# PSUM banks and waits of the chunkwise mLSTM state update in the tensor and vector streams

A Trainium2 kernel in raw Bass, reviewed for correctness before it was run.

## The reference

~~~python
import math, functools
import jax, jax.numpy as jnp
from jax import lax
import numpy as np
D_MODEL = 1024
BATCH = 1
SEQ = 1024
DEPTH = 1
CTX_LEN = 256
GRID_W = 64
D_MIX = D_MODEL
MLSTM_HEADS = 4
MLSTM_HEAD_DIM = D_MODEL // 8
D_MLSTM = MLSTM_HEADS * MLSTM_HEAD_DIM
FOURIER_GROUPS = 8
FOURIER_GROUP_DIM = (D_MIX - D_MLSTM) // FOURIER_GROUPS
D_FOURIER = FOURIER_GROUPS * FOURIER_GROUP_DIM
N_DIRS = 2
N_GATE_COLS = N_DIRS * 2 * MLSTM_HEADS
D_IN_PROJ = 4 * D_MLSTM + N_GATE_COLS + D_FOURIER
SPLITS = (2 * D_MLSTM, 3 * D_MLSTM, 4 * D_MLSTM, 4 * D_MLSTM + N_GATE_COLS)
CHUNK = 128
CONV_K = 3
N_EXPERTS = 64
TOP_K = 8
D_EXPERT = D_MODEL // 4
ROUTED_SCALE = 2.5
EXPERT_BLOCK = 128
DEEPNORM_ALPHA = (2.0 * DEPTH) ** 0.25
DEEPNORM_BETA = (8.0 * DEPTH) ** -0.25
LN_EPS = 1e-5
kernel_name = "hybrid_mlstm_fourier_moe_diffusion_block"
def layer_norm(x):
    xf = x.astype(jnp.float32)
    mu = xf.mean(-1, keepdims=True)
    var = jnp.mean(jnp.square(xf - mu), -1, keepdims=True)
    return ((xf - mu) * lax.rsqrt(var + LN_EPS)).astype(x.dtype)
def layer_norm_affine(x, gain, bias):
    return (layer_norm(x) * gain + bias).astype(x.dtype)
def modulate(u, shift, scale):
    return u * (1.0 + scale) + shift
def conv_grid(u, w, b, rows):
    bsz, n, ch = u.shape
    img = u.reshape(bsz, rows, GRID_W, ch)
    out = lax.conv_general_dilated(img, w[:, :, None, :], window_strides=(1, 1), padding="SAME",
                                   dimension_numbers=("NHWC", "HWIO", "NHWC"), feature_group_count=ch)
    return out.reshape(bsz, n, ch) + b
def conv_seq(u, w, b):
    ch = u.shape[-1]
    out = lax.conv_general_dilated(u, w[CONV_K // 2][:, None, :], window_strides=(1,), padding="SAME",
                                   dimension_numbers=("NWC", "WIO", "NWC"), feature_group_count=ch)
    return out + b
def split_heads(u):
    bsz, n, _ = u.shape
    return u.astype(jnp.float32).reshape(bsz, n, MLSTM_HEADS, MLSTM_HEAD_DIM).transpose(0, 2, 1, 3)
def zero_states(bsz):
    c0 = jnp.zeros((bsz, MLSTM_HEADS, MLSTM_HEAD_DIM, MLSTM_HEAD_DIM), jnp.float32)
    n0 = jnp.zeros((bsz, MLSTM_HEADS, MLSTM_HEAD_DIM), jnp.float32)
    m0 = jnp.zeros((bsz, MLSTM_HEADS), jnp.float32)
    return ((c0, n0, m0), (c0, n0, m0))
def mlstm_chunkwise(q, k, v, log_i, log_f, state):
    bsz, nh, n, dh = q.shape
    nc = n // CHUNK
    def to_chunks(t):
        return jnp.moveaxis(t.reshape(bsz, nh, nc, CHUNK, *t.shape[3:]), 2, 0)
    tri = jnp.tril(jnp.ones((CHUNK, CHUNK), dtype=bool))
    def step(carry, inp):
        c_prev, n_prev, m_prev = carry
        qc, kc, vc, li, lf = inp
        b = jnp.cumsum(lf, axis=-1)
        log_d = jnp.where(tri, b[..., :, None] - b[..., None, :] + li[..., None, :], -jnp.inf)
        m_t = jnp.maximum(b + m_prev[..., None], log_d.max(-1))
        d = jnp.exp(log_d - m_t[..., None])
        inter = jnp.exp(b + m_prev[..., None] - m_t)
        s = jnp.einsum("bhtd,bhsd->bhts", qc, kc) * d
        num = jnp.einsum("bhts,bhsd->bhtd", s, vc) + inter[..., None] * jnp.einsum("bhvd,bhtd->bhtv", c_prev, qc)
        den = s.sum(-1) + inter * jnp.einsum("bhd,bhtd->bht", n_prev, qc)
        h = num / jnp.maximum(jnp.abs(den), jnp.exp(-m_t))[..., None]
        b_last = b[..., -1]
        log_w = b_last[..., None] - b + li
        m_new = jnp.maximum(b_last + m_prev, log_w.max(-1))
        w = jnp.exp(log_w - m_new[..., None])
        decay = jnp.exp(b_last + m_prev - m_new)
        c_new = decay[..., None, None] * c_prev + jnp.einsum("bhs,bhsv,bhsd->bhvd", w, vc, kc)
        n_new = decay[..., None] * n_prev + jnp.einsum("bhs,bhsd->bhd", w, kc)
        return (c_new, n_new, m_new), h
    state, h = lax.scan(step, state, (to_chunks(q), to_chunks(k), to_chunks(v), to_chunks(log_i), to_chunks(log_f)))
    return jnp.moveaxis(h, 0, 2).reshape(bsz, nh, n, dh), state
def mixer_heads(stream, shift, scale, w_in, conv_fn, conv_w, conv_b, gate_b, states):
    proj = modulate(layer_norm(stream), shift, scale) @ w_in
    qk_pre, v, o_pre, g, f_in = jnp.split(proj, SPLITS, axis=-1)
    qk = jax.nn.silu(conv_fn(qk_pre, conv_w, conv_b))
    q, k = jnp.split(qk, 2, axis=-1)
    q = split_heads(q)
    k = split_heads(k) * MLSTM_HEAD_DIM ** -0.5
    v = split_heads(v)
    bsz, n, _ = g.shape
    pre = (g.reshape(bsz, n, N_DIRS, 2, MLSTM_HEADS) + gate_b).astype(jnp.float32)
    pre = jnp.transpose(pre, (2, 3, 0, 4, 1))
    log_i = pre[:, 0]
    log_f = jax.nn.log_sigmoid(pre[:, 1])
    h_fwd, st_fwd = mlstm_chunkwise(q, k, v, log_i[0], log_f[0], states[0])
    rev = lambda t: jnp.flip(t, axis=2)
    h_bwd, st_bwd = mlstm_chunkwise(rev(q), rev(k), rev(v), rev(log_i[1]), rev(log_f[1]), states[1])
    return h_fwd + rev(h_bwd), o_pre, f_in, (st_fwd, st_bwd)
def mlstm_readout(h, o_pre, head_g):
    bsz, nh, n, dh = h.shape
    hn = jnp.transpose(layer_norm(h), (0, 2, 1, 3)).reshape(bsz, n, nh * dh)
    return (hn * head_g * jax.nn.sigmoid(o_pre.astype(jnp.float32))).astype(o_pre.dtype)
def fourier_mix(u):
    bsz, n, _ = u.shape
    grp = u.astype(jnp.float32).reshape(bsz, n, FOURIER_GROUPS, FOURIER_GROUP_DIM)
    spec = jnp.fft.fft2(grp, axes=(1, 3), norm="ortho")
    return jnp.real(spec).reshape(bsz, n, D_FOURIER).astype(u.dtype)
def mixer_residual(stream, h_m, o_pre, f_in, gate, head_g, w_out, ln_g, ln_b):
    mix = jnp.concatenate([mlstm_readout(h_m, o_pre, head_g), fourier_mix(f_in)], axis=-1) @ w_out
    return layer_norm_affine(DEEPNORM_ALPHA * stream + gate * mix, ln_g, ln_b)
def moe_ffn(h, w_router, router_bias, w_expert_gu, w_expert_down, w_shared_gu, w_shared_down):
    bsz, n, d = h.shape
    t = h.reshape(bsz * n, d)
    n_tok = t.shape[0]
    n_assign = n_tok * TOP_K
    scores = jax.nn.sigmoid((t @ w_router).astype(jnp.float32))
    _, idx = lax.top_k(scores + router_bias.astype(jnp.float32), TOP_K)
    sel = jnp.take_along_axis(scores, idx, axis=-1)
    gate_w = ROUTED_SCALE * sel / sel.sum(-1, keepdims=True)
    flat_e = idx.reshape(-1)
    order = jnp.argsort(flat_e)
    sorted_e = flat_e[order]
    sizes = jnp.bincount(flat_e, length=N_EXPERTS)
    padded = (sizes + EXPERT_BLOCK - 1) // EXPERT_BLOCK * EXPERT_BLOCK
    start = jnp.cumsum(sizes) - sizes
    pad_end = jnp.cumsum(padded)
    pad_start = pad_end - padded
    dest = pad_start[sorted_e] + jnp.arange(n_assign) - start[sorted_e]
    n_rows = (n_assign + EXPERT_BLOCK - 1) // EXPERT_BLOCK * EXPERT_BLOCK + N_EXPERTS * EXPERT_BLOCK
    n_blocks = n_rows // EXPERT_BLOCK
    row_tok = jnp.zeros((n_rows,), jnp.int32).at[dest].set((order // TOP_K).astype(jnp.int32))
    row_w = jnp.zeros((n_rows,), jnp.float32).at[dest].set(gate_w.reshape(-1)[order])
    block_e = jnp.minimum(jnp.searchsorted(pad_end, jnp.arange(n_blocks) * EXPERT_BLOCK, side="right"), N_EXPERTS - 1)
    xb = t[row_tok].reshape(n_blocks, EXPERT_BLOCK, d)
    def expert_block(args):
        xblk, e = args
        g, u = jnp.split(xblk @ w_expert_gu[e], 2, axis=-1)
        return (jax.nn.silu(g) * u) @ w_expert_down[e]
    yb = lax.map(expert_block, (xb, block_e)).reshape(n_rows, d)
    routed = jax.ops.segment_sum(yb * row_w[:, None].astype(yb.dtype), row_tok, num_segments=n_tok)
    sg, su = jnp.split(t @ w_shared_gu, 2, axis=-1)
    shared = (jax.nn.silu(sg) * su) @ w_shared_down
    return (routed + shared).reshape(bsz, n, d)
def channel_residual(stream, shift, scale, gate, w_router, router_bias, w_expert_gu, w_expert_down,
                     w_shared_gu, w_shared_down, ln_g, ln_b):
    y = moe_ffn(modulate(layer_norm(stream), shift, scale), w_router, router_bias,
                w_expert_gu, w_expert_down, w_shared_gu, w_shared_down)
    return layer_norm_affine(DEEPNORM_ALPHA * stream + gate * y, ln_g, ln_b)
def setup_inputs(seed: int = 0) -> dict:
    key = jax.random.key(seed)
    ks = jax.random.split(key, 24)
    def nrm(k, shape, scale):
        return scale * jax.random.normal(k, shape, jnp.float32)
    f_bias = jnp.linspace(3.0, 6.0, MLSTM_HEADS, dtype=jnp.float32)
    gate_b = jnp.stack([nrm(ks[9], (DEPTH, N_DIRS, MLSTM_HEADS), 0.1),
                        f_bias + nrm(ks[10], (DEPTH, N_DIRS, MLSTM_HEADS), 0.1)], axis=2)
    return {
        "x": nrm(ks[0], (BATCH, SEQ, D_MODEL), 1.0),
        "c": nrm(ks[1], (BATCH, D_MODEL), 1.0),
        "ctx": nrm(ks[2], (BATCH, CTX_LEN, D_MODEL), 1.0),
        "c_ctx": nrm(ks[3], (D_MODEL,), 1.0),
        "w_ada": nrm(ks[4], (DEPTH, D_MODEL, 6 * D_MODEL), 0.5 * D_MODEL ** -0.5),
        "b_ada": nrm(ks[5], (DEPTH, 6 * D_MODEL), 0.02),
        "w_in": nrm(ks[6], (DEPTH, D_MODEL, D_IN_PROJ), D_MODEL ** -0.5),
        "conv_w": nrm(ks[7], (DEPTH, CONV_K, CONV_K, 2 * D_MLSTM), 1.0 / CONV_K),
        "conv_b": nrm(ks[8], (DEPTH, 2 * D_MLSTM), 0.02),
        "gate_b": gate_b,
        "head_g": 1.0 + nrm(ks[11], (DEPTH, D_MLSTM), 0.02),
        "w_out": nrm(ks[12], (DEPTH, D_MIX, D_MODEL), DEEPNORM_BETA * D_MIX ** -0.5),
        "ln1_g": 1.0 + nrm(ks[13], (DEPTH, D_MODEL), 0.02),
        "ln1_b": nrm(ks[14], (DEPTH, D_MODEL), 0.02),
        "w_router": nrm(ks[15], (DEPTH, D_MODEL, N_EXPERTS), D_MODEL ** -0.5),
        "router_bias": nrm(ks[16], (DEPTH, N_EXPERTS), 0.01),
        "w_expert_gu": nrm(ks[17], (DEPTH, N_EXPERTS, D_MODEL, 2 * D_EXPERT), D_MODEL ** -0.5),
        "w_expert_down": nrm(ks[18], (DEPTH, N_EXPERTS, D_EXPERT, D_MODEL), DEEPNORM_BETA * D_EXPERT ** -0.5),
        "w_shared_gu": nrm(ks[19], (DEPTH, D_MODEL, 2 * D_EXPERT), D_MODEL ** -0.5),
        "w_shared_down": nrm(ks[20], (DEPTH, D_EXPERT, D_MODEL), DEEPNORM_BETA * D_EXPERT ** -0.5),
        "ln2_g": 1.0 + nrm(ks[21], (DEPTH, D_MODEL), 0.02),
        "ln2_b": nrm(ks[22], (DEPTH, D_MODEL), 0.02),
    }
def reference(x, c, ctx, c_ctx, w_ada, b_ada, w_in, conv_w, conv_b, gate_b, head_g, w_out, ln1_g, ln1_b,
              w_router, router_bias, w_expert_gu, w_expert_down, w_shared_gu, w_shared_down, ln2_g, ln2_b):
    rows = x.shape[1] // GRID_W
    latent_conv = functools.partial(conv_grid, rows=rows)
    for l in range(DEPTH):
        mod_x = [m[:, None, :] for m in jnp.split(jax.nn.silu(c) @ w_ada[l] + b_ada[l], 6, axis=-1)]
        mod_c = jnp.split(jax.nn.silu(c_ctx) @ w_ada[l] + b_ada[l], 6, axis=-1)
        h_c, o_c, f_c, ctx_states = mixer_heads(ctx, mod_c[0], mod_c[1], w_in[l], conv_seq, conv_w[l], conv_b[l],
                                                gate_b[l], zero_states(ctx.shape[0]))
        h_x, o_x, f_x, _ = mixer_heads(x, mod_x[0], mod_x[1], w_in[l], latent_conv, conv_w[l], conv_b[l],
                                       gate_b[l], ctx_states)
        x = mixer_residual(x, h_x, o_x, f_x, mod_x[2], head_g[l], w_out[l], ln1_g[l], ln1_b[l])
        x = channel_residual(x, mod_x[3], mod_x[4], mod_x[5], w_router[l], router_bias[l], w_expert_gu[l],
                             w_expert_down[l], w_shared_gu[l], w_shared_down[l], ln2_g[l], ln2_b[l])
        if l + 1 < DEPTH:
            ctx = mixer_residual(ctx, h_c, o_c, f_c, mod_c[2], head_g[l], w_out[l], ln1_g[l], ln1_b[l])
            ctx = channel_residual(ctx, mod_c[3], mod_c[4], mod_c[5], w_router[l], router_bias[l], w_expert_gu[l],
                                   w_expert_down[l], w_shared_gu[l], w_shared_down[l], ln2_g[l], ln2_b[l])
    return x
_drawn_inputs = setup_inputs
def setup_inputs(seed=0):
    import zlib
    import numpy as np
    out = dict(_drawn_inputs(seed))
    spreads = {}
    factors = {'ctx': 7.257,
     'c_ctx': 5.605,
     'conv_b': 8.0,
     'head_g': 33.219,
     'ln2_g': 7.511,
     'ln2_b': 7.771}
    for name, (base, spread) in spreads.items():
        noise = np.random.default_rng([zlib.crc32(name.encode()), seed]).standard_normal(out[name].shape)
        drawn = base * np.exp(spread * noise) if base else spread * noise
        out[name] = __import__('jax').numpy.asarray(drawn.astype(out[name].dtype))
    for name, factor in factors.items():
        out[name] = (out[name] * factor).astype(out[name].dtype)
    return out
~~~

## The kernel before

This version passed the check below.

Parts that the change does not touch are left out, as marked.

~~~python
from contextlib import ExitStack
import numpy as np
import concourse.bass as bass
from concourse import mybir
P = 128
D = 1024
KT = D // P
SEQ = 1024
CTX = 256
NTC = CTX // P
NTX = SEQ // P
NT = NTC + NTX
HEADS = 4
DH = 128
DM = HEADS * DH
DF = 512
VW = DH + 1
NE = 64
TOPK = 8
DE = 256
XW = D + NE
MAXB = P
NBUF = 2
WE = KT * 2 * DE + (DE // P) * D
ALPHA = 2.0 ** 0.25
EPS = 1e-5
KSCALE = DH ** -0.5
ROUTED = 2.5
BIG = 1e30
NEV = SEQ // 4 + 1
NOD = SEQ // 4
GW = 66
RP = 32 + HEADS
GP = 96 + HEADS
CHUNKS = tuple([("key", h) for h in range(4)] + [("query", h) for h in range(4)] + [("value", 0), ("gate", 0)]
               + [("value", h) for h in range(1, 4)] + [("out", h) for h in range(4)])
NCH = len(CHUNKS)
GH = 18
ALU = mybir.AluOpType
ACT = mybir.ActivationFunctionType
AX = mybir.AxisListType.X
# ... lines 42 to 45 left out
C_ID, C_MF, C_MB, C_ONE, C_LT, C_IOTA = (i * P for i in range(6))
C_HALF = C_IOTA + P
C_TOK = C_HALF + 16
C_P = C_TOK + 64
C_CD = C_P + 7
C_END = C_CD + 256
ARENA = 48192
def constant_tiles():
# ... lines 54 to 74 left out
    od = 2 * np.pi * (np.outer(n, 2 * np.arange(NOD) + 1) % SEQ) / SEQ
    half = np.where(n == SEQ // 4, 0.5, 1.0)[:, None]
    dft = np.zeros((SEQ // 4 + 1, 2 * NEV + 2 * NOD), np.float32)
    dft[:, 0:NEV] = half * np.cos(ev)
    dft[:, NEV:2 * NEV] = np.sin(ev)
    dft[:, 2 * NEV:2 * NEV + NOD] = np.cos(od)
    dft[0:SEQ // 4, 2 * NEV + NOD:] = (half * np.sin(od))[1:]
    return c, np.ascontiguousarray(dft)
def projection_chunks(w_in):
# ... lines 84 to 95 left out
def build(nc, a, out):
    ctx = ExitStack()
    with ctx:
        def sb(name, cols, dt=F32, parts=P):
            return ctx.enter_context(nc.sbuf_tensor(name, [parts, cols], dt))
        sems = {}
        def sem(name):
            if name not in sems:
                sems[name] = ctx.enter_context(nc.semaphore(name))
# ... lines 105 to 128 left out
        COL = sb("COL", NT * 24)
        dgl = sb("dgl", NT * 8)
        DEC = sb("DEC", NT * 8)
# ... lines 132 to 146 left out
        psum = ctx.enter_context(nc.psum_tensor("psum", [P, 8 * 512], F32))
# ... lines 148 to 161 left out
        FOLDS = [at(C0 + o, 1025) for o in (6144, 7172, 14600, 16920)]
        half_sum = at(C0 + 15628, 513)
        FOLD_AT = (0, 257, 513, 769)
        G = [at(C0 + o, 2048).rearrange("p (c s n) -> p c s n", c=4, s=4) for o in (4096, 17948)]
        GX = arena[0:1, C0 + 8200:C0 + 8712].rearrange("p (c n) -> p c n", c=4)
        CSW = 2 * NEV + 2 * NOD
        CS = at(C0 + 12288, 2 * CSW).rearrange("p (j n) -> p j n", j=2)
        CSX = arena[0:1, C0 + 12288 + 2 * CSW:C0 + 12288 + 2 * CSW + NEV]
# ... lines 170 to 184 left out
        V = at(C0 + 11264, NT * 4 * VW).rearrange("p (t h n) -> p t h n", t=NT, h=4)
        vT = at(C0 + 16424, 512)
        oT = [at(C0 + 9216 + 512 * i, 512) for i in range(4)]
        O = at(B0 + NT * 4 * VW, 4096).rearrange("p (h n) -> p h n", h=4)
        NR = NT * P
# ... lines 190 to 193 left out
        colsA, colsB = row(1)[0:GP], row(2)[0:RP]
        kM = at(A0, 5120).rearrange("p (t n) -> p t n", t=NT)
        H = at(A0 + 5120, 4096).rearrange("p (t n) -> p t n", t=NTX)
        qI = at(A0 + 9216, 1024).rearrange("p (b n) -> p b n", b=2)
        HB = B0
        Dt = at(HB, 1024).rearrange("p (b n) -> p b n", b=2)
        vw = at(HB + 1024, 1032).rearrange("p (b h n) -> p b h n", b=2, h=4)
        Cst = at(HB + 2056, 1032).rearrange("p (b h n) -> p b h n", b=2, h=4)
        bcast = [at(D0 + 1024 * i, 1024).rearrange("p (v h n) -> p v h n", v=2, h=4) for i in range(3)]
        logd = at(D0 + 3072, 1024).rearrange("p (b h n) -> p b h n", b=2, h=4)
# ... lines 204 to 213 left out
        KB = 2 * WE + 1024
        sc, bs, rp, wt, sl = (at(KB + i * 512, 512) for i in range(5))
        KC = KB + 8 * 512
# ... lines 217 to 228 left out
        NOH = 3
# ... lines 230 to 237 left out
        T_WORD, T_X, T_PAIR = 0, P + 2, 2 * P + 2
# ... lines 239 to 251 left out
        MX = 4 * WE + 2 * XW
# ... lines 253 to 270 left out
        YBANKS = (psum[:, 2 * 512:4 * 512], psY, psum[:, 0:1024])
        x1_dram = nc.dram_tensor("x1_rows", [SEQ, D], F32, kind="Internal").ap()
        t_dram = nc.dram_tensor("t_rows", [SEQ, XW], F32, kind="Internal").ap()
        o_dram = nc.dram_tensor("output_gates", [P, 4 * SEQ], F32, kind="Internal").ap()
        y_dram = nc.dram_tensor("sum_rows", [SEQ, D], F32, kind="Internal").ap()
        spare = nc.dram_tensor("spare_rows", [NBUF, D], F32, kind="Internal").ap()
        grow = nc.dram_tensor("modulation_rows", [4, D], F32, kind="Internal").ap()
        job_rows = nc.dram_tensor("job_rows", [2, NT, 2 * HEADS * P], F32, kind="Internal").ap()
        def cols(t, o, n):
            return t[:, o:o + n] if isinstance(o, int) else t[:, bass.ds(o, n)]
        def word_of(engine, b):
            return engine.value_load(cols(tbl, b, 1), min_val=0, max_val=NE * P - 1)
        def fields(w):
            return (w >> 6) & 1, w & 63
        def pair_of(engine, i):
            w = engine.value_load(cols(tbl, i + T_PAIR, 1), min_val=0, max_val=(1 << 23) - 1)
            o1 = w & 63
            o2 = o1 + ((w >> 9) & 1)
            o3 = o2 + ((w >> 10) & 1)
            return ((w >> 6) & 1, o1), ((w >> 7) & 1, o2), ((w >> 8) & 1, o3), (w >> 11) & 63, (w >> 17) & 63
        def drows(w, n0, n1):
            return w.rearrange("(p k) n -> p k n", k=8)[:, :, n0:n1]
        def tiles_of(s):
            return (s, NTC - 1 - s) if s < NTC else (s, NTC + NT - 1 - s)
        STREAM = [(i, kind, h, part) for i, (kind, h) in enumerate(CHUNKS) for part in range(2 if kind in ("query", "out") else 3)]
        ENDS = [1 + max(q for q, job in enumerate(STREAM) if job[0] == i) for i in range(NCH)]
        NSTREAM = len(STREAM)
        NCONV = 8
        FIRST_GATE = next(q for q, job in enumerate(STREAM) if job[1] == "gate")
        FIRST_OUT = next(q for q, job in enumerate(STREAM) if job[1] == "out")
        VALUES = [q for q, job in enumerate(STREAM) if job[1] == "value"]
        NVAL = len(VALUES)
        HIGH_X, HIGH_C, HIGH_W = 0, 9, 10
        PART_TILES = ((NTC, 4), (NTC + 4, 4), (0, NTC))
        KBANKS = (3, 0)
        JOBS = [(s, d, tiles_of(s)[d]) for s in range(NT) for d in range(2)]
        NJ = len(JOBS)
        def weight_split(i):
            return HIGH_W + i + 1 if i else HIGH_C
        MASK_READY, WT_READY, SLOTS_READY, EB_READY, IDX_READY = range(1, 6)
        FIRSTX = 2 * NTC
        HTILES = [t - NTC for s, d, t in JOBS[FIRSTX + NTX:]]
        PIECES = [(m, h) for m in (2, 3, 4, 5) for h in range(2)]
        ROWBANKS = ((6, 7), (0, 1), (2, 3), (6, 7))
        SUM_BEHIND = (2, 4, 5, 7)
        XG = [t // 2 for t in range(NT)]
        YG = [0, 1, 2, 2, 3, 3, 3, 3]
        GATEPARTS = [(CTX, CTX + 512, 512), (CTX + 512, CTX, 512), (0, 0, CTX)]
        PROJ = [psN, psY, psX] + [psY if j % 2 else psN for j in range(3, NTX)]
        MIXBANKS = (0, 7)
        GROUPS = [(0, 2), (2, 4), (6, 4)]
        AB_DONE_0, FOURIER_MM_0, QK_DONE_0 = 8, 17, 33
        QTMP_READY_0, CV_EVAC_0 = 8, 16
        MOD_READY_0, MROW_READY_0, QTMP_USED_0, CONV_DONE_0 = 2, 3, 7, 15
        ROWS_ZERO, RF_READY, COLA_READY, W_READY, E_READY, I_READY, RM_READY, DGL_READY, COLS_READY = range(24, 33)
        TT_EVAC_0, SC_READY_0 = 0, 8
        POS_DONE_0 = 0
        MODC_MM_0, ROW_MM_0 = 2, 3
        block = ctx.enter_context(nc.Block())
        S = sem
        @block.sync
        def _(sp):
            sp.dma_start(ccol[:, :], a["cc"]).then_inc(S("c_in"), 16)
            for m in range(2):
                sp.dma_start(rows01[m], a["b_ada"][0:1, m * D:(m + 1) * D].to_broadcast([2, D])).then_inc(S("b_in"), 16)
            def load_x(tiles):
                for t in tiles:
                    sp.dma_start(xin[t], a["toks"][P * t:P * t + P, :]).then_inc(S(f"tile_in{XG[t]}"), 16)
            def load_ada(m, h):
                sp.dma_start(ada[m][:, 4 * h:4 * h + 4, :], drows(a["w_ada"], m * D, (m + 1) * D)[:, 4 * h:4 * h + 4, :]).then_inc(S(f"ada_in{2 * m + h}"), 16)
            load_ada(0, 0)
            load_x(range(2))
            load_ada(0, 1)
            sp.dma_start(cst[:, :], a["const"]).then_inc(S("const_in"), 16)
            load_x(range(2, 4))
            load_ada(1, 0)
            load_x(range(4, 6))
            load_ada(1, 1)
            load_x(range(6, 10))
            def load_piece(i):
                m, h = PIECES[i]
                if i >= 2:
                    sp.wait_ge(S("piece_used"), i - 1)
                sp.dma_start(piece[i % 2], drows(a["w_ada"], m * D, (m + 1) * D)[:, 4 * h:4 * h + 4, :]).then_inc(S(f"piece_in{i % 2}"), 16)
            sp.dma_start(wf, drows(a["w_f"], 0, DF)).then_inc(S("wf_in"), 16)
            load_piece(0)
            sp.wait_ge(S("ada_mm"), 2)
            for g in range(3):
                sp.dma_start(mrows[g], a["b_ada"][0:1, (g + 2) * D:(g + 3) * D]).then_inc(S("brow_in"), 16)
            sp.dma_start(CS, a["dft"][0:2 * P, :].rearrange("(j p) n -> p j n", p=P)).then_inc(S("cs_in"), 16)
            sp.dma_start(CSX, a["dft"][2 * P:2 * P + 1, 0:NEV]).then_inc(S("cs_in"), 16)
            sp.wait_ge(S("tr_done"), 24)
# ... lines 363 to 416 left out
            sp.wait_ge(S("N_done"), 16)
            sp.wait_ge(S("C_half"), 2 * NJ)
            sp.wait_ge(S("mrow_out"), 32)
            sp.dma_start(g1B, grow[0:1, :].to_broadcast([P, D])).then_inc(S("rows1_in"), 16)
# ... lines 421 to 512 left out
        def _(pool):
# ... lines 514 to 527 left out
            pool.wait_ge(S("front_dve"), QTMP_USED_0 + 8)
            pool.memset(V[:, :, :, DH:VW], 1.0).then_inc(S("pool_filled"), 1)
            pool.wait_ge(S("pool_filled"), 3)
            pool.wait_ge(S("v_evac"), NVAL)
# ... lines 532 to 551 left out
            for q, (s, d, t) in enumerate(JOBS):
                if FIRSTX <= q + 1 < NJ:
                    log_decay(q + 1 - FIRSTX)
                if q >= 2:
                    pool.wait_ge(S("U_half"), 2 * (q - 1))
                c0 = s * 24 + 8 + 4 * d
                pool.tensor_tensor(vw[:, q % 2], V[:, t], COL[:, c0:c0 + 4].unsqueeze(2).to_broadcast([P, 4, VW]), ALU.mult).then_inc(S("vw_ready"), 1)
            for g in range(NTX // 2):
                head_rstd(g)
# ... lines 561 to 621 left out
        def _(act):
# ... lines 623 to 758 left out
            for t in range(NT):
                act.wait_ge(S("okm_mm"), t + 1)
                act.mul(kM[:, t], bank(KBANKS[t % 2]), KSCALE).then_inc(S("kM_evac"), 1)
            act.wait_ge(S("front_dve"), COLS_READY)
            for x in range(16):
# ... lines 764 to 915 left out
        def _(pe):
# ... lines 917 to 952 left out
            for i in range(8):
# ... lines 954 to 959 left out
                if i in SUM_BEHIND:
# ... lines 961 to 964 left out
                    for h2 in range(2):
                        ins = mm(bank(ROWBANKS[g][h2])[0:1, :], ones[:, 0:1], wsum[g % 2][:, 512 * h2:512 * h2 + 512], start=True, stop=True)
                    ins.then_inc(S("ada_mm"), 1)
            pe.wait_ge(S("front_dve"), MROW_READY_0 + 3)
            for c in range(4):
                pe.wait_ge(S("folded"), c + 1)
                for j in range(2):
                    if c >= 2:
                        pe.wait_ge(S("ab_dve") if j else S("ab_act"), c - 1)
                    for g in range(4):
                        o = FOLD_AT[g] + P * j
                        ins = mm(bank(2 * (c % 2) + j)[:, P * g:P * g + P], FOLDS[c][:, o:o + P], cst[:, C_CD + P * (g % 2):C_CD + P * (g % 2) + P], start=True, stop=True)
                    ins.then_inc(S("front_mm"), 1)
            pe.wait_ge(S("front_evac"), 8)
            for c in range(4):
                ins = mm(bank(4)[0:1, P * c:P * c + P], FOLDS[c][:, 2 * P:2 * P + 1], cst[:, C_CD:C_CD + P], start=True, stop=True)
            ins.then_inc(S("front_mm"), 1)
            pe.wait_ge(S("ab_act"), 4)
            pe.wait_ge(S("ab_dve"), 4)
            pe.wait_ge(S("cs_in"), 32)
            for c in range(4):
# ... lines 986 to 990 left out
                for g in range(4):
# ... lines 992 to 997 left out
                    if g == 0:
                        ins = mm(y, GX[:, c], CSX, start=False, stop=True)
                    ins.then_inc(S("front_mm"), 1)
            def row_columns():
# ... lines 1002 to 1010 left out
                pe.wait_ge(S("front_dve"), DGL_READY)
                mm(bank(7)[:, RP * NT:RP * NT + NT * 8], cst[0:RP, C_ONE:C_ONE + P], dgl[0:RP, :], start=True, stop=True).then_inc(S("rows_mm"), 1)
            def value_transposes(v):
                i, kind, h, part = STREAM[VALUES[v]]
# ... lines 1015 to 1025 left out
                if q == 2:
                    pe.wait_ge(S("front_low"), HIGH_C + 2)
                if q >= 4:
                    pe.wait_ge(S("front_evac"), CV_EVAC_0 + q - 3)
                if 0 <= q - 4 - FIRST_GATE < 3:
                    pe.wait_ge(S("gates_read"), q - 4 - FIRST_GATE + 1)
                n, o = (512, CTX + 512 * part) if part < 2 else (CTX, 0)
                for k in range(8):
                    wh, wl = (w[i % 2][:, P * k:P * k + P] for w in (wq_high, wq_low))
                    uh = u_high[:, k, o - CTX:o - CTX + n] if part < 2 else uc_high[:, k]
                    mm(bank(q % 4)[:, 0:n], wh, uh, start=(k == 0), stop=False)
                    mm(bank(q % 4)[:, 0:n], wh, u_low[:, k, o:o + n], start=False, stop=False)
                    ins = mm(bank(q % 4)[:, 0:n], wl, uh, start=False, stop=(k == 7))
                ins.then_inc(S("front_mm"), 1)
                if q - 1 in VALUES:
                    value_transposes(VALUES.index(q - 1))
                if (kind, h, part) == ("out", 1, 1):
                    row_columns()
            pe.wait_ge(S("silu_done"), 8)
            pe.wait_ge(S("siluc_done"), 4)
            pe.wait_ge(S("front_evac"), CV_EVAC_0 + NSTREAM - 2)
            for t in range(NT):
                if t >= 2:
                    pe.wait_ge(S("kM_evac"), t - 1)
                for h in range(4):
                    src = kTc[:, h, P * t:P * t + P] if t < NTC else qkT[:, 4 + h, P * (t - NTC):P * (t - NTC) + P]
                    ins = pe.transpose(bank(KBANKS[t % 2])[:, P * h:P * h + P], src, ident)
                ins.then_inc(S("okm_mm"), 1)
            pe.wait_ge(S("front_dve"), COLS_READY)
            pe.wait_ge(S("kM_evac"), NT)
            pe.wait_ge(S("v_evac"), NVAL)
            pe.wait_ge(S("pool_filled"), 3)
            pe.wait_ge(S("front_evac"), CV_EVAC_0 + NSTREAM)
            def scores(x):
                s, d, t = JOBS[x + FIRSTX]
                c = t - NTC
                if x >= 2:
                    pe.wait_ge(S("P_ready"), x - 1)
                for h in range(4):
                    ins = mm(bank(x % 2)[:, P * h:P * h + P], qkT[:, 4 + h, P * c:P * c + P], qkT[:, h, P * c:P * c + P], start=True, stop=True)
                ins.then_inc(S("SD_done"), 1)
            def update(q, half, b):
                s, d, t = JOBS[q]
                for i in range(2):
                    h = 2 * half + i
                    ins = mm(bank(b)[:, 256 * i:256 * i + VW], kM[:, t, P * h:P * h + P], vw[:, q % 2, h], start=True, stop=True)
                ins.then_inc(S("U_half"), 1)
                return ins
            for q, (s, d, t) in enumerate(JOBS):
                x = q - FIRSTX
                if 0 <= x + 1 < 16:
                    scores(x + 1)
                pe.wait_ge(S("vw_ready"), q + 1)
                if q >= 1:
                    pe.wait_ge(S("C_half"), 2 * q)
                update(q, 0, 7)
                update(q, 1, 6)
                if x >= 0:
                    pe.wait_ge(S("qI_ready"), x + 1)
                if x >= 0:
                    pe.wait_ge(S("P_ready"), x + 1)
                    if x >= 1:
                        pe.wait_ge(S("h_read"), x)
                    for h in range(4):
                        o = psN[:, 512 * (h // 2) + 256 * (h % 2):512 * (h // 2) + 256 * (h % 2) + VW]
                        mm(o, Dt[:, x % 2, P * h:P * h + P], V[:, t, h], start=True, stop=False)
                        ins = mm(o, qI[:, x % 2, P * h:P * h + P], Cst[:, d, h], start=False, stop=True)
                    ins.then_inc(S("N_done"), 1)
            def project(j, ks):
                for h in range(2):
                    o = PROJ[j][:, 512 * h:512 * h + 512]
                    for k in ks:
                        ins = mm(o, mixT[:, k, P * j:P * j + P], wout[:, k, 512 * h:512 * h + 512], start=(k == 4), stop=(k == 3))
                return ins
            pe.wait_ge(S("woutf_in"), 16)
            pe.wait_ge(S("P_ready"), 16)
            project(2, range(4, 8))
            pe.wait_ge(S("C_half"), 2 * len(JOBS))
            project(1, range(4, 8))
            def head_transposes(n_):
                j = HTILES[n_]
                pe.wait_ge(S("h_normed"), n_ + 1)
                if n_ >= 2:
                    pe.wait_ge(S("mix_dve"), n_ - 1)
                for h in range(4):
                    ins = pe.transpose(bank(MIXBANKS[n_ % 2])[:, P * h:P * h + P], H[:, j, P * h:P * h + P], ident)
                ins.then_inc(S("mixt_done"), 1)
            head_transposes(0)
            head_transposes(1)
            pe.wait_ge(S("h_read"), 16)
            project(0, range(4, 8))
            for n_ in range(2, NTX):
                head_transposes(n_)
            pe.wait_ge(S("mix_dve"), NTX)
            pe.wait_ge(S("wout_in"), 16)
            def t_transposes(i):
                pe.wait_ge(S("ln_ready"), i + 1)
                if i >= 1:
                    pe.wait_ge(S("mlp_evac"), TT_EVAC_0 + i)
                else:
                    pe.wait_ge(S("y_read"), 3)
                for k in range(8):
                    ins = pe.transpose(bank(k // 4)[:, P * (k % 4):P * (k % 4) + P], lnt[:, i % 2, k::8], ident)
                ins.then_inc(S("tt_done"), 1)
            for j in range(NTX):
                if j >= 3:
                    pe.wait_ge(S("y_read"), j - 1)
                    project(j, range(4, 8))
                project(j, range(4)).then_inc(S("proj_done"), 1)
                if j == 3:
                    t_transposes(0)
                if j >= 3:
                    t_transposes(j - 2)
            def shared_gu(j):
                pe.wait_ge(S("t_low"), j + 1)
                if j < 2:
                    pe.wait_ge(S("y_read"), NTX - 1)
                for k in range(8):
# ... lines 1144 to 1177 left out
            def slots_of(j):
                pe.wait_ge(S("onehot_ready"), j + 1)
                for k in range(TOPK):
                    ins = mm(bank(2)[:, 0:P], oneP[:, j % NOH, k], oneB[:, j % NOH, k], start=(j == 0 and k == 0), stop=(j == NTX - 1 and k == TOPK - 1), skip_group_check=True)
                ins.then_inc(S("onehot_used"), 1)
            pe.wait_ge(S("ws_in"), 48)
# ... lines 1184 to 1196 left out
            below = bank(0).rearrange("p (j e) -> p j e", j=8)
            mm(below, lt_r, mkv, start=True, stop=True)
            for i in range(NTX - 1):
                mm(below[:, i + 1:], ones_r, mkv[:, i].unsqueeze(1).to_broadcast([P, NTX - 1 - i, NE]), start=False, stop=True, skip_group_check=True)
            pe.wait_ge(S("mask_sum"), 1)
            mm(bank(1)[:, 0:NE], ones_r, mask_sum, start=True, stop=True).then_inc(S("route_mm"), 1)
            shared_turn(1)
            shared_down(0)
# ... lines 1205 to 1209 left out
            pe.wait_ge(S("route_step"), EB_READY)
            mm(bank(1)[0:1, 0:P], ebc, ident, start=True, stop=True)
            mm(bank(1)[0:1, P:2 * P], xid, ident, start=True, stop=True).then_inc(S("route_mm"), 1)
            slots_of(0)
            shared_down(2)
# ... lines 1215 to 1296 left out
            def add_first(j):
# ... lines 1298 to 1306 left out
                for h, y in enumerate(result(j)):
                    o = slice(512 * h, 512 * h + 512)
                    if by_pe:
                        mm(y, alphaI, x1_in[j][:, o], start=True, stop=False)
                    mm(y, hot[:, 0, j], zh[0][:, o], start=not by_pe, stop=False)
                    mm(y, hot[:, 0, j], zl[0][:, o], start=False, stop=False)
            def add_rest(j):
# ... lines 1314 to 1320 left out
                for h, y in enumerate(result(j)):
                    ins = mm(y, ident, yres[j][:, 512 * h:512 * h + 512], start=False, stop=True)
                ins.then_inc(S("y_acc"), 1)
            add_first(0)
# ... lines 1325 to 1332 left out
        def _(dve):
            n = {"c": 0}
            def link(ins):
                n["c"] += 1
                ins.then_inc(S("dve_step"), 1)
                dve.wait_ge(S("dve_step"), n["c"])
            tt, ts, stt = dve.tensor_tensor, dve.tensor_scalar, dve.scalar_tensor_tensor
            def moments(x, o, done, st=stats):
                dve.bn_stats(st[:, 0:6], x[:, 0:512])
# ... lines 1342 to 1356 left out
            def modulation_rows(v):
                dve.wait_ge(S("b_in"), 32)
                dve.wait_ge(S("ada_mm"), v + 1)
                for h in range(2):
                    r01 = rows01[v][:, 512 * h:512 * h + 512]
                    ins = stt(r01, r01, float(v), bank(4 + 2 * v + h)[0:2, :], ALU.add, ALU.add)
                ins.then_inc(S("front_dve"), 1)
            for t in range(NT - 2):
# ... lines 1365 to 1380 left out
            def weigh_rows(i):
                g, half = i // 2, i % 2
                acc = wsum[g % 2]
                dve.wait_ge(S(f"piece_in{i % 2}"), 16 * (i // 2 + 1))
                if half:
                    dve.wait_ge(S("piece_used"), i)
                elif g >= 2:
                    dve.wait_ge(S("ada_mm"), ROW_MM_0 + g - 1)
                for kc in range(4):
                    c = silc[:, 2 * (4 * half + kc):2 * (4 * half + kc) + 1]
                    src = piece[i % 2][:, kc, :]
                    ins = stt(acc, src, c, acc, ALU.mult, ALU.add) if half or kc else ts(acc, src, c, None, ALU.mult)
                    if kc < 3:
                        link(ins)
                ins.then_inc(S("piece_used"), 1)
            def modulation_row(g):
                dve.wait_ge(S("brow_in"), 64)
                dve.wait_ge(S("ada_mm"), ROW_MM_0 + g + 1)
                for h in range(2):
                    o = mrows[g][:, 512 * h:512 * h + 512]
                    ins = stt(o, o, 1.0 if g == 2 else 0.0, bank(ROWBANKS[g][h])[0:1, :], ALU.add, ALU.add)
                ins.then_inc(S("front_dve"), 1)
            dve.wait_ge(S("sil_ready"), 1)
# ... lines 1404 to 1461 left out
            for i, (kind, h) in enumerate(CHUNKS[0:NCONV]):
# ... lines 1463 to 1465 left out
                for n_, tap in enumerate((0, 1, 2, 3, 5, 6, 7, 8)):
                    src = cbuf[i % 2][:, tap // 3:tap // 3 + 16, tap % 3:tap % 3 + 64]
                    ins = stt(acc, src, convw[:, 9 * c + tap:9 * c + tap + 1], acc, ALU.mult, ALU.add)
                    if n_ < 7 or kind == "key":
                        link(ins)
                    if n_ == 3:
                        weight_low(i + 2)
                if kind == "key":
                    for tap in (0, 2):
                        ins = stt(caccc[i % 2], cbufc[:, tap:tap + 256], convw[:, 9 * c + 3 + tap:9 * c + 4 + tap], caccc[i % 2], ALU.mult, ALU.add)
                        if tap == 0:
                            link(ins)
# ... lines 1478 to 1495 left out
            dve.wait_ge(S("rl_step"), 3)
            link(stt(Rl, Rf, 0.0, Rl, ALU.min, ALU.subtract))
            for s in range(NT):
                ins = dve.tensor_tensor_scan(Rb[:, P * s:P * s + P], Rl[:, P * s:P * s + P], zrow[0:RP, :], 0.0, ALU.add, ALU.add)
# ... lines 1500 to 1512 left out
            tt(v3(Rw), v3(Ra), v3(Rm)[:, :, P - 1:P].to_broadcast([RP, NT, P]), ALU.subtract).then_inc(S("front_dve"), 1)
            stt(Re, Rb, -1.0, Rm, ALU.mult, ALU.subtract).then_inc(S("front_dve"), 1)
            dve.wait_ge(S("front_dve"), E_READY)
            tt(v3(Ri), mprev[0:RP, 0:NT].unsqueeze(2).to_broadcast([RP, NT, P]), v3(Rm), ALU.subtract).then_inc(S("front_dve"), 1)
# ... lines 1517 to 1546 left out
            dve.wait_ge(S("okm_mm"), 1)
            link(dve.memset(Cst.rearrange("p b h n -> p (b h n)"), 0.0))
            dve.wait_ge(S("front_dve"), COLS_READY)
            def weigh(x):
                dve.wait_ge(S("SD_done"), x + 1)
                dve.wait_ge(S("D_ready"), x + 1)
                stt(Dt[:, x % 2], bank(x % 2), KSCALE, Dt[:, x % 2], ALU.mult, ALU.mult).then_inc(S("P_ready"), 1)
            def head_stats(g):
                for n_ in (2 * g, 2 * g + 1):
                    j = HTILES[n_]
                    if n_:
                        dve.wait_ge(S("hmv_ready"), n_)
                    for h in range(4):
                        ins = dve.bn_stats(hst[:, 6 * h:6 * h + 6], H[:, j, P * h:P * h + P])
                    link(ins)
                    for h in range(4):
                        ins = dve.bn_aggr(hmv[:, n_, h], hst[:, 6 * h:6 * h + 6])
                    ins.then_inc(S("hmv_ready"), 1)
            def gated(n_):
                j = HTILES[n_]
                dve.wait_ge(S("mixt_done"), n_ + 1)
                tt(mixT[:, 0:4, P * j:P * j + P], bank(MIXBANKS[n_ % 2]).rearrange("p (h n) -> p h n", h=4), O[:, :, P * j:P * j + P], ALU.mult).then_inc(S("mix_dve"), 1)
            def inter(x):
                s, d, t = JOBS[x + FIRSTX]
                dve.wait_ge(S(f"job_in{x % 3}"), 16 * (x // 3 + 1))
                if x >= 2:
                    dve.wait_ge(S("N_done"), x - 1)
                ri = bcast[x % 3][:, 0]
                c = t - NTC
                tt(qI[:, x % 2].rearrange("p (h n) -> p h n", h=4), qkT[:, 0:4, P * c:P * c + P],
                   ri[:, :, ::-1] if d else ri, ALU.mult).then_inc(S("qI_ready"), 1)
            for q, (s, d, t) in enumerate(JOBS):
                x = q - FIRSTX
                if 0 <= x + 1 < 16:
                    inter(x + 1)
                if 0 <= x + 1 < 16:
                    weigh(x + 1)
                if q == NJ - 1:
                    dve.wait_ge(S("h_read"), 15)
                    head_stats(0)
                if x >= 0:
                    dve.wait_ge(S("N_done"), x + 1)
                dve.wait_ge(S("U_half"), 2 * q + 2)
                for half in (1, 0):
                    for i in range(2):
                        h = 2 * half + i
                        dc = DEC[:, 8 * s + 4 * d + h:8 * s + 4 * d + h + 1]
                        ins = stt(Cst[:, d, h], Cst[:, d, h], dc, bank(6 if half else 7)[:, 256 * i:256 * i + VW], ALU.mult, ALU.add)
                    ins.then_inc(S("C_half"), 1)
                if x >= 0:
                    c = t - NTC
                    num = psN.rearrange("p (b i n) -> p b i n", b=2, i=2)
                    den4 = den[:, :].rearrange("p (b i) -> p b i", b=2)
                    c0 = s * 24 + 16 + 4 * d
                    e4 = COL[:, c0:c0 + 4].rearrange("p (b i) -> p b i", b=2)
                    link(stt(den4, num[:, :, :, DH], -1.0, e4, ALU.mult, ALU.max))
                    link(tt(den4, num[:, :, :, DH], den4, ALU.max))
                    link(dve.reciprocal(rec[:, :], den[:, :]))
                    r4 = rec[:, :].rearrange("p (b i) -> p b i", b=2).unsqueeze(3).to_broadcast([P, 2, 2, DH])
                    if s - NTC < 4:
                        ins = tt(H[:, c].rearrange("p (b i n) -> p b i n", b=2, i=2), num[:, :, :, 0:DH], r4, ALU.mult)
                    else:
                        for h in range(4):
                            hh = H[:, c, P * h:P * h + P]
                            ins = stt(hh, num[:, h // 2, h % 2, 0:DH], rec[:, h:h + 1], hh, ALU.mult, ALU.add)
                    ins.then_inc(S("h_read"), 1)
            dve.wait_ge(S("h_read"), 16)
            head_stats(1)
            head_stats(2)
            dve.wait_ge(S("o_in"), 16)
            gated(0)
            gated(1)
            head_stats(3)
            for n_ in range(2, NTX):
                gated(n_)
            dve.wait_ge(S("rows1_in"), 80)
            dve.wait_ge(S("mixt_done"), NTX)
            def residual(j):
                y = ytmp[:, j % 2]
                dve.wait_ge(S("proj_done"), j + 1)
                tt(y, PROJ[j], g1B, ALU.mult).then_inc(S("y_read"), 1)
                dve.wait_ge(S("y_read"), j + 1)
                dve.wait_ge(S(f"xres_in{j % 2}"), 16 * (j // 2 + 1))
                stt(y, xres[:, j % 2], ALPHA, y, ALU.mult, ALU.add).then_inc(S("res_used"), 1)
                dve.wait_ge(S("res_used"), j + 1)
                moments(y, mvj[:, j % 2], "y_mv")
            def first_norm(j):
                y = ytmp[:, j % 2]
                dve.wait_ge(S("y_rstd"), j + 1)
                link(stt(y, y, mvj[:, j % 2, 0:1], lg1, ALU.subtract, ALU.mult))
                if j >= 2:
                    dve.wait_ge(S(f"x1_out{j % 2}"), 16 * (j // 2))
                link(stt(x1[:, j % 2], y, rstd[:, j % 2:j % 2 + 1], lb1, ALU.mult, ALU.add))
                moments(x1[:, j % 2], mvk[:, j % 2], "x1_mv", hst[:, 0:12])
            def second_norm(j):
                dve.wait_ge(S("x1_rstd"), j + 1)
                if j >= 2:
                    dve.wait_ge(S(f"t_out{j % 2}"), 16 * (j // 2))
                    dve.wait_ge(S("tt_done"), j - 1)
                link(stt(lnt[:, j % 2], x1[:, j % 2], mvk[:, j % 2, 0:1], sc2B, ALU.subtract, ALU.mult))
                stt(lnt[:, j % 2], lnt[:, j % 2], rstd[:, 2 + j % 2:3 + j % 2], sh2B, ALU.mult, ALU.add).then_inc(S("ln_ready"), 1)
            def shared_gu_low(c):
                dve.wait_ge(S("ws_hi"), c + 1)
# ... lines 1650 to 1752 left out
            def table_words():
                link(dve.tensor_tensor_scan(ordinal, first, zrow[0:1, :], 0.0, ALU.add, ALU.add))
                link(ts(more_come, ordinal, nfill[0:1, NE - 1:NE], None, ALU.is_lt))
                link(tt(first, first, more_come, ALU.mult))
                link(stt(more_come, first, 64.0, ordinal, ALU.mult, ALU.add))
                link(stt(more_come, expert, 128.0, more_come, ALU.mult, ALU.add))
                link(ts(tbl[:, T_WORD:T_WORD + P], more_come, -1.0, None, ALU.add))
                link(dve.memset(tbl[:, P:P + 2], 0))
            def table_pairs():
                half = P // 2
                pair = more_come[:, 0:half]
                one = slice(1, P, 2)
                link(stt(pair, first[:, one], 64.0, ordinal[:, one], ALU.mult, ALU.add))
                link(stt(pair, ordinal[:, one], -512.0, pair, ALU.mult, ALU.add))
                for row, weight in ((first, 128.0), (ordinal, -512.0)):
                    link(stt(pair[:, 0:half - 1], row[:, 2:P:2], weight, pair[:, 0:half - 1], ALU.mult, ALU.add))
                    link(stt(pair[:, 0:half - 1], row[:, 3:P:2], 2.0 * abs(weight), pair[:, 0:half - 1], ALU.mult, ALU.add))
                link(stt(pair[:, 0:half - 1], expert[:, 3:P:2], 2048.0, pair[:, 0:half - 1], ALU.mult, ALU.add))
                link(stt(pair[:, 0:half - 2], expert[:, 4:P:2], 131072.0, pair[:, 0:half - 2], ALU.mult, ALU.add))
                link(ts(tbl[:, T_PAIR:T_PAIR + half], pair, -1.0, None, ALU.add))
                dve.sem_inc(S("table_ready"), 1)
            def onehots(j):
# ... lines 1775 to 1806 left out
            link(dve.memset(idxT[:, P:P + 3], SEQ))
            stt(idxT[:, 0:P], bank(2)[:, 0:P], -1.0, Ttmp, ALU.add, ALU.add).then_inc(S("route_step"), 1)
            dve.wait_ge(S("route_step"), IDX_READY)
            dve.sem_inc(S("table_ready"), 1)
# ... lines 1811 to 1832 left out
            def h_rows(b, p):
                dve.wait_ge(S("m_xb"), b + 1)
                dve.wait_ge(S("m_sg"), b + 1)
                stt(hx[:, p], bank(3 + p)[:, DE:2 * DE], gcol[:, p:p + 1], sg[:, p], ALU.mult, ALU.mult).then_inc(S("m_hx"), 1)
            w_low(0, 0, range(4))
            dve.wait_ge(S("sdown_done"), NTX)
# ... lines 1839 to 1876 left out
            def finish(i):
                y = YBANKS[i % 3]
                dve.wait_ge(S("y_mv"), NTX + i + 1)
                stt(yres[i], y, ymean[:, i:i + 1], lg2, ALU.add, ALU.mult).then_inc(S("y_used"), 1)
                dve.wait_ge(S("y_used"), i + 1)
                dve.wait_ge(S("y_rstd"), NTX + i + 1)
                stt(yres[i], yres[i], rstd[:, i:i + 1], lb2, ALU.mult, ALU.add).then_inc(S("out_ready"), 1)
            z_low(0)
            dve.wait_ge(S("block_done"), 2 * rest + 3)
            tt(z_full[1], psum[:, 0:1024], g2B, ALU.mult).then_inc(S("z_ready"), 1)
            z_low(1)
            for j in range(NTX):
# ... lines 1889 to 1892 left out
                else:
# ... lines 1894 to 1896 left out
                    if j == 6:
                        dve.wait_ge(S("tail_in"), 48)
                    stt(y, x1_in[j], ALPHA, y, ALU.mult, ALU.add).then_inc(S("y_ready"), 1)
                if j >= 2:
                    finish(j - 2)
            finish(NTX - 2)
            finish(NTX - 1)
def kernel(**inputs):
# ... lines 1905 to 1936 left out
    for name, v in arrays.items():
        v = np.ascontiguousarray(v)
        feed[f"in_{name}"] = v
        aps[name] = nc.dram_tensor(f"in_{name}", v.shape, F32, kind="ExternalInput").ap()
    out = nc.dram_tensor("out_0", (SEQ, D), F32, kind="ExternalOutput").ap()
# ... lines 1942 to 1945 left out
~~~

## The change

The change double-buffers the PSUM output of the per-job state update in the bidirectional mLSTM recurrence. Even jobs write banks 2 and 5 and odd jobs write banks 7 and 6, so TensorE can compute the update of job q while VectorE is still folding job q-1 into `Cst`. TensorE's wait on `C_half` is relaxed by one job to match. One wait is added before the early output projection that takes over one of the newly used banks.

~~~diff
--- before.py
+++ after.py
@@ -317,8 +317,9 @@
         YG = [0, 1, 2, 2, 3, 3, 3, 3]
         GATEPARTS = [(CTX, CTX + 512, 512), (CTX + 512, CTX, 512), (0, 0, CTX)]
         PROJ = [psN, psY, psX] + [psY if j % 2 else psN for j in range(3, NTX)]
         MIXBANKS = (0, 7)
+        UBANKS = ((2, 5), (7, 6))
         GROUPS = [(0, 2), (2, 4), (6, 4)]
         AB_DONE_0, FOURIER_MM_0, QK_DONE_0 = 8, 17, 33
         QTMP_READY_0, CV_EVAC_0 = 8, 16
         MOD_READY_0, MROW_READY_0, QTMP_USED_0, CONV_DONE_0 = 2, 3, 7, 15
@@ -1063,24 +1064,24 @@
                     pe.wait_ge(S("P_ready"), x - 1)
                 for h in range(4):
                     ins = mm(bank(x % 2)[:, P * h:P * h + P], qkT[:, 4 + h, P * c:P * c + P], qkT[:, h, P * c:P * c + P], start=True, stop=True)
                 ins.then_inc(S("SD_done"), 1)
-            def update(q, half, b):
+            def update(q, half):
                 s, d, t = JOBS[q]
                 for i in range(2):
                     h = 2 * half + i
-                    ins = mm(bank(b)[:, 256 * i:256 * i + VW], kM[:, t, P * h:P * h + P], vw[:, q % 2, h], start=True, stop=True)
+                    ins = mm(bank(UBANKS[q % 2][half])[:, 256 * i:256 * i + VW], kM[:, t, P * h:P * h + P], vw[:, q % 2, h], start=True, stop=True)
                 ins.then_inc(S("U_half"), 1)
                 return ins
             for q, (s, d, t) in enumerate(JOBS):
                 x = q - FIRSTX
                 if 0 <= x + 1 < 16:
                     scores(x + 1)
                 pe.wait_ge(S("vw_ready"), q + 1)
-                if q >= 1:
-                    pe.wait_ge(S("C_half"), 2 * q)
-                update(q, 0, 7)
-                update(q, 1, 6)
+                if q >= 2:
+                    pe.wait_ge(S("C_half"), 2 * (q - 1))
+                update(q, 0)
+                update(q, 1)
                 if x >= 0:
                     pe.wait_ge(S("qI_ready"), x + 1)
                 if x >= 0:
                     pe.wait_ge(S("P_ready"), x + 1)
@@ -1098,8 +1099,9 @@
                         ins = mm(o, mixT[:, k, P * j:P * j + P], wout[:, k, 512 * h:512 * h + 512], start=(k == 4), stop=(k == 3))
                 return ins
             pe.wait_ge(S("woutf_in"), 16)
             pe.wait_ge(S("P_ready"), 16)
+            pe.wait_ge(S("C_half"), 2 * (NJ - 1))
             project(2, range(4, 8))
             pe.wait_ge(S("C_half"), 2 * len(JOBS))
             project(1, range(4, 8))
             def head_transposes(n_):
@@ -1590,9 +1592,9 @@
                 for half in (1, 0):
                     for i in range(2):
                         h = 2 * half + i
                         dc = DEC[:, 8 * s + 4 * d + h:8 * s + 4 * d + h + 1]
-                        ins = stt(Cst[:, d, h], Cst[:, d, h], dc, bank(6 if half else 7)[:, 256 * i:256 * i + VW], ALU.mult, ALU.add)
+                        ins = stt(Cst[:, d, h], Cst[:, d, h], dc, bank(UBANKS[q % 2][half])[:, 256 * i:256 * i + VW], ALU.mult, ALU.add)
                     ins.then_inc(S("C_half"), 1)
                 if x >= 0:
                     c = t - NTC
                     num = psN.rearrange("p (b i n) -> p b i n", b=2, i=2)
~~~

## The check

The check is the build for the chip, then a run in the instruction-level simulator with its race detector on. The run must end, and the outputs must be finite and agree with the reference within bounds. The ways it can end:

A. it passes
B. a data race: two accesses to the same memory (SBUF, PSUM or DRAM) that nothing orders, a PSUM bank conflict among them
C. a semaphore race: a wait that different increments can meet, or an increment or clear that is not ordered with a wait and can change what the wait sees
D. deadlock or hang: instructions wait on each other for ever, whether the build finds the cycle, the simulator stops, or the run times out
E. NaN or inf turns up in an output or on the way
F. wrong values: finite, but they differ from the reference by more than the check allows
G. a read of memory that was never written or still holds another tile's data, or an access out of bounds
H. the build refuses the kernel: no space, an operand or instruction that the hardware rules do not allow, or a check of the builder such as low-precision accumulation
I. the chip stops the program with an error

## The review, before the run

**Bank map.** The definitions of `psN`, `psX` and `psY` are not shown, so they have to be inferred.
- Scores use banks 0 and 1, and `MIXBANKS` is 0 and 7.
- `t_transposes(0)` waits `y_read` 3 before writing banks 0 and 1, so `PROJ[2]` = `psX` holds bank 1. It must avoid bank 0, which gives banks 1–2.
- `project(1)` waited for every `C_half` and must avoid bank 7, so `psY` is 5–6.
- That leaves 3–4 for `psN`, and makes banks 2 and 5 the two idle ones during the recurrence.

**First use of banks 2 and 5 (q = 0).**
- The stream has 12+8+3+3+9+8 = 43 parts in banks q % 4. Part 42 is the last in bank 2.
- `pe.wait_ge(S("front_evac"), CV_EVAC_0 + NSTREAM)` covers it.
- Bank 5 may have held Fourier results, value transposes or row columns. `v_evac` NVAL and `front_dve` COLS_READY both stand before the loop. Those evacuations are in omitted lines, so this place deserves the least trust. The same waits already protected banks 6 and 7.

**Reuse of an update bank.** `update(q)` overwrites what job q-2 left. `C_half` rises by two per job, so `2 * (q - 1)` means jobs 0..q-2 have been read. For q = 2 the wait is 2, which is job 0 complete. Jobs 0 and 1 need no wait because they use different pairs.

**PSUM collision.** The Trainium skill's PSUM page says two engines on one bank and quadrant collide even on disjoint columns. PE writing job q and VectorE reading job q-1 now use disjoint pairs, (2,5) against (7,6). The reader of job q waits `U_half` 2q+2, after both halves. Scores (0, 1) and `psN` (3, 4) do not overlap either pair.

**`Cst` read by TensorE.** This is the real risk of relaxing the wait, because it also ordered `mm(o, qI..., Cst[:, d, h])`.
- `JOBS` alternates d, so job q needs the state left by job q-2 and no later.
- At q = 4 (x = 0) the wait is 6, so jobs 0–2 are done and job 2 is the last with d = 0. At q = 5 the wait is 8, and job 3 is included.
- The later overwrite of `Cst[:, d]` by VectorE still waits `N_done` x+1.

**`Cst` on VectorE itself.** The in-place update reads what job q-2 wrote on the same engine. The order is carried by `C_half` 2(q-1) to PE, then `U_half` 2q+2 back. The old chain also covered q-1, but q-1 writes the other d. The initial memset is linked.

**Other buffers in the loop.**
- `vw`: Pool writes slot q % 2 after `U_half` 2(q-1), and PE reads after `vw_ready` q+1. Safe.
- `psN`, `den`, `rec`, `H`: ordered by `h_read` x and `N_done` x+1, untouched.
- `Dt`, `qI` and score banks: `P_ready`, `qI_ready`, `N_done`, untouched.

**After the loop.**
- `project(2)` starts in banks 1–2. The last even job is 18, and the new wait `2 * (NJ - 1)` = 38 covers jobs 0..18. `P_ready` 16 frees bank 1.
- `project(1)` in banks 5–6 waits 40. Bank 7 for the second head transpose is behind the same wait.
- `project(0)` waits `h_read` 16.

**Deadlock.** The loop waits only became weaker. The new wait of 38 needs VectorE to finish job 18, which depends on nothing PE does after its loop. Job 19's extra wait, `h_read` 15, is also reached without `project(2)`.

**Semaphores.** `C_half` and `U_half` each have one producing engine and total 40. PE running one job ahead only exceeds a `wait_ge` threshold and is harmless.

**Indices and numerics.** `UBANKS[1] = (7, 6)` keeps the old half-to-bank mapping, and writer and reader use the same expression. Columns 0:129 and 256:385 are written with `start=True, stop=True` before they are read. The arithmetic and its order are unchanged.

Chances: A 91%, B 4%, C 1%, D 1%, E 0.5%, F 1%, G 0.5%, H 0.5%, I 0.5%.

Forecast: A

## The result

The version passed the check. It also gave the right result on a Trainium2 chip.

## Which parts matter

Each of these was run through the same check:

- the change without its part at lines 1102 to 1102 (from `project(2, range(4, 8))`) of the kernel before: passed the check

## Why

**Update banks against their reader.** TensorE writes `bank(UBANKS[q % 2][half])` and VectorE reads the same expression, so jobs of equal parity share a pair. `pe.wait_ge(S("C_half"), 2 * (q - 1))` stands before `update(q, 0)`. VectorE adds two per job, so at q = 2 the wait is 2 (job 0 read) and at q = 5 it is 8 (jobs 0 to 3 read). That is exactly through job q-2, the last user of the pair.

A threshold of `2 * (q - 2)` would let job 2 write banks 2 and 5 with no job folded (not run). The Trainium skill's PSUM page describes two engines on one bank and quadrant as a collision even on disjoint columns, so this could be a bank conflict as well as lost data.

**Data in the other direction.** VectorE waits `dve.wait_ge(S("U_half"), 2 * q + 2)`, which needs both halves of job q. If TensorE is one job ahead, the count is larger but the wait means the same thing.

**`Cst` read by TensorE.** `JOBS` alternates d, so job q reads the state left by job q-2. At x = 0 (q = 4) the relaxed wait is 6 and job 2 is done. From x = 1 on, `pe.wait_ge(S("h_read"), x)` before the numerator matmuls already implies job q-1's fold, since its `h_read` follows its `C_half` on VectorE. At q = 4 the waits on `qI_ready` 1 and `P_ready` 1 before those matmuls also come after job 2's fold: VectorE raises both from `inter(0)` and `weigh(0)` in its trip q = 3, behind that fold in its stream. So by VectorE's program order the relaxed wait is not the sole order for this read in any trip.

**`Cst` overwritten by VectorE.** `dve.wait_ge(S("N_done"), x + 1)` still stands before the fold, so TensorE has read the old state.

**The projection after the loop.** The run without `pe.wait_ge(S("C_half"), 2 * (NJ - 1))` passed the check, so that line is not what makes this version pass. The printed code explains it. At q = 19, x = 15, TensorE waits `h_read` 15. The fifteenth `h_read` comes from job 18 (x = 14), after job 18's fold and after three `link` calls in the same stream. Job 18 is the last reader of banks 2 and 5, so it has finished before `project(2, range(4, 8))`. Job 19 uses banks 7 and 6, and `project(1)` keeps its own wait of `2 * len(JOBS)`, which is 40.

**First use of banks 2 and 5.** The 43 projection parts rotate over banks 0 to 3, and part 42 is the last in bank 2. `pe.wait_ge(S("front_evac"), CV_EVAC_0 + NSTREAM)` stands before the loop.

**Progress.** The loop waits were only lowered, and the added wait needs job 18's fold, which depends on TensorE work issued earlier.

**Not settled.** The definitions of `psN`, `psX` and `psY` are among the lines left out, so their banks are inferred. The earlier users of bank 5 are likewise only partly visible. The pass says no conflict was found there, but not which line prevents it.

## On a chip

This version also gave the right result on a Trainium2 chip, so that run leaves no known failure. The Trainium skill's PSUM page says the hardware does not stall on a bank collision but ends with an error status and damaged data. The version without the added wait is shown only in the simulator, and nothing shown gives its behaviour on a chip.

## The review in hindsight

The forecast was right. The deciding step was counting `C_half` against bank parity: "`2 * (q - 1)` means jobs 0..q-2 have been read", followed by the check that `JOBS` alternates d, so `Cst` needs nothing newer than job q-2.

There is one real flaw, and it did not affect the forecast. On the projection the review wrote that "the new wait `2 * (NJ - 1)` = 38 covers jobs 0..18". The count is true, but the review treated the line as the protection without asking what TensorE had already waited for. The run with that line left out passed. `pe.wait_ge(S("h_read"), x)` with x = 15, in the last trip, already places job 18's fold before the projection.

The same omission made the `Cst` concern look wider than it was. From x = 1 on, `h_read` orders that read too, and at q = 4 `qI_ready` 1 and `P_ready` 1 come from VectorE instructions placed after job 2's fold.

The review rightly marked the earlier users of bank 5 as the place of least trust.

## What to carry to other kernels

When a producer is allowed one more job ahead, count the lowered wait against the last user of each buffer set, then check separately every other datum the old wait ordered. Here that datum was `Cst`: because jobs alternate direction it needs nothing newer than job q-2, which the lowered wait still covers. For an added wait, list what the same engine has already waited for, because an earlier wait on another semaphore may imply it, as the run without it suggests. In PSUM, count by bank and quadrant rather than by address.
